# A change to a kernel

A Trainium2 kernel in Tile for eight cores. Each change is traced through the code before it is run; then its result is given, and at the end why.

## The inputs

From the reference program:

~~~python
D_MODEL = 1024
BATCH = 1
SEQ = 1024
DEPTH = 1
DEC_BATCH = 1
DEC_SEQ = 512
PAST_LEN = 128
ATTN_WIDTH = D_MODEL // 2
CONV_WIDTH = D_MODEL - ATTN_WIDTH
HEAD_DIM = 64
N_HEADS = ATTN_WIDTH // HEAD_DIM
N_KV_HEADS = 2
KV_GROUP = N_HEADS // N_KV_HEADS
KV_WIDTH = N_KV_HEADS * HEAD_DIM
IN_WIDTH = ATTN_WIDTH + 2 * KV_WIDTH + 2 * CONV_WIDTH
CONV_K = 31
GRID_W = 64
ROPE_THETA = 10000.0
AXIS_DIM = HEAD_DIM // 2
Q_BLOCK = 128
N_EXPERTS = 16
EXPERT_FF = 2 * D_MODEL
CAPACITY_FACTOR = 2
EPS = 1e-6
kernel_name = "hymba_attn_conformer_ec_moe_encoder"
_drawn_inputs = setup_float32
def setup_float32(seed: int = 0) -> dict:
    key = jax.random.key(0)
    ks = jax.random.split(key, 20)
    f32 = jnp.float32
    def nrm(k, shape, scale):
        return jax.random.normal(k, shape, f32) * scale
    def gain(k, shape):
        return 1.0 + 0.02 * jax.random.normal(k, shape, f32)
    return {
        "x_prompt": nrm(ks[0], (BATCH, SEQ, D_MODEL), 1.0),
        "x_sample": nrm(ks[1], (DEC_BATCH, DEC_SEQ, D_MODEL), 1.0),
        "attn_norm_g": gain(ks[2], (DEPTH, D_MODEL)),
        "w_in": nrm(ks[3], (DEPTH, D_MODEL, IN_WIDTH), D_MODEL ** -0.5),
        "q_norm_g": gain(ks[4], (DEPTH, HEAD_DIM)),
        "k_norm_g": gain(ks[5], (DEPTH, HEAD_DIM)),
        "conv_dw_w": nrm(ks[6], (DEPTH, CONV_K, CONV_WIDTH), CONV_K ** -0.5),
        "conv_dw_b": nrm(ks[7], (DEPTH, CONV_WIDTH), 0.02),
        "conv_ln_g": gain(ks[8], (DEPTH, CONV_WIDTH)),
        "conv_ln_b": nrm(ks[9], (DEPTH, CONV_WIDTH), 0.02),
        "attn_out_g": gain(ks[10], (DEPTH, ATTN_WIDTH)),
        "conv_out_g": gain(ks[11], (DEPTH, CONV_WIDTH)),
        "w_out": nrm(ks[12], (DEPTH, D_MODEL, D_MODEL), D_MODEL ** -0.5),
        "ffn_norm_g": gain(ks[13], (DEPTH, D_MODEL)),
        "w_router": nrm(ks[14], (DEPTH, D_MODEL, N_EXPERTS), D_MODEL ** -0.5),
        "w_gate": nrm(ks[15], (DEPTH, N_EXPERTS, D_MODEL, EXPERT_FF), D_MODEL ** -0.5),
        "w_up": nrm(ks[16], (DEPTH, N_EXPERTS, D_MODEL, EXPERT_FF), D_MODEL ** -0.5),
        "w_down": nrm(ks[17], (DEPTH, N_EXPERTS, EXPERT_FF, D_MODEL), EXPERT_FF ** -0.5),
    }
def setup_float32(seed=0):
    import zlib
    import numpy as np
    out = dict(_drawn_inputs(seed))
    spreads = {}
    factors = {'q_norm_g': 4.269,
     'k_norm_g': 3.853,
     'conv_ln_g': 4.043,
     'conv_ln_b': 4.695,
     'attn_out_g': 4.389,
     'conv_out_g': 4.23,
     'ffn_norm_g': 4.272}
    for name, (base, spread) in spreads.items():
        noise = np.random.default_rng([zlib.crc32(name.encode()), seed]).standard_normal(out[name].shape)
        drawn = base * np.exp(spread * noise) if base else spread * noise
        out[name] = __import__('jax').numpy.asarray(drawn.astype(out[name].dtype))
    for name, factor in factors.items():
        out[name] = (out[name] * factor).astype(out[name].dtype)
    return out
def setup_inputs():
    return {k: jnp.asarray(v).astype(jnp.bfloat16) for k, v in setup_float32(0).items()}
~~~

## The kernel

This version passes the check below. Parts that the changes do not touch are left out, as marked.

~~~python
import contextlib
import numpy as np
import concourse.bass as bass
import concourse.tile as tile
from concourse import mybir
F32 = mybir.dt.float32
BF = mybir.dt.bfloat16
FP = mybir.dt.float16
ACT = mybir.ActivationFunctionType
ALU = mybir.AluOpType
AX = mybir.AxisListType
ET = mybir.EngineType
GRP = [list(range(8))]
EPS = 1e-6
# ... lines 15 to 35 left out
def _tables():
# ... lines 37 to 48 left out
    pc = np.zeros((8, 128, 8 + 256), np.float32)
# ... lines 50 to 66 left out
    return c16, c32, pc, np.arange(1024, dtype=np.float16)[None]
def kernel(tc, ins, outs):
    nc = tc.nc
    pe, dve, act, pool, sp = nc.tensor, nc.vector, nc.scalar, nc.gpsimd, nc.sync
    pid = sp.partition_id()
    xp, xs = ins["x_prompt"][0], ins["x_sample"][0]
# ... lines 73 to 77 left out
    with contextlib.ExitStack() as st:
        RG = st.enter_context(tc.tile_pool(name="RG", bufs=1))
        cst = st.enter_context(tc.tile_pool(name="cst", bufs=1))
# ... lines 81 to 83 left out
        dr = st.enter_context(tc.tile_pool(name="dr", bufs=1, space=bass.MemoryType.DRAM))
        st.enter_context(tc.manual_schedule(engines={ET.PE, ET.SP}))
        def R(shape, dt, name, kb):
            return RG.tile(shape, dt, name=name, offset=int(kb * KB))
        def T2(shape, dt, name):
            return f2.tile(shape, dt, name=name, tag="f2")
        def PS(shape, dt, name):
            return ps.tile(shape, dt, name=name, tag="b")
        def S(shape, name, dt=F32):
            n = int(np.prod(shape[1:])) * mybir.dt.size(dt)
            tag = 32 if n <= 32 else 64 if n <= 64 else 1024 if n > 512 else 512
            return sm.tile(shape, dt, name=name, tag=f"s{tag}", bufs=(24 if tag == 32 else 4))
# ... lines 96 to 107 left out
        sp.dma_start(out=x0[:], in_=xp[bass.ds(pid * 128, 128), :])
# ... lines 109 to 111 left out
        sp.dma_start(out=xt1[0:16, :], in_=xp[bass.ds((pid * 128 + 1008) % 1024, 16), :])
        sp.dma_start(out=xt1[16:32, :], in_=xp[bass.ds((pid * 128 + 128) % 1024, 16), :])
        sp.dma_start(out=xt1[32:48, :], in_=xs[bass.ds((pid * 64 + 496) % 512, 16), :])
        sp.dma_start(out=xt1[48:112, :], in_=xs[bass.ds(pid * 64, 64), :])
        sp.dma_start(out=xt1[112:128, :], in_=xs[bass.ds((pid * 64 + 64) % 512, 16), :])
        wkv = R([128, 8, 256], BF, "wkv", 24)
        sp.dma_start(out=wkv[:], in_=win[:, :, 512:768])
        pcs = cst.tile([128, 264], F32, name="pcs")
        sp.dma_start(out=pcs[:], in_=pc_t[bass.ds(pid, 1), :, :].rearrange("a p c -> (a p) c"))
        dwr = R([32, 512], BF, "dwr", 148)
        pool.memset(dwr[:], 0.0)
        act.dma_start(out=dwr[0:31, :], in_=ins["conv_dw_w"][0])
        qkg = cst.tile([128, 2, 64], BF, name="qkg")
        act.dma_start(out=qkg[:, 0, :], in_=ins["q_norm_g"][0, :].partition_broadcast(128))
# ... lines 126 to 134 stand in the diff
            if h == 0:
                sp.dma_start(out=wq[:], in_=win[:, :, 0:512])
        sp.dma_start(out=xS2[0:64, :], in_=xs[bass.ds(pid * 64, 64), :])
        sp.dma_start(out=xS2[64:128, :], in_=xs[bass.ds(pid * 64, 64), :])
        dwb = cst.tile([128, 4], BF, name="dwb")
        act.dma_start(out=dwb[:], in_=ins["conv_dw_b"][0, :].rearrange("(c p) -> p c", p=128), allow_slow_non_contiguous=True)
        gb = R([128, 4, 512], BF, "gb", 154)
        for i, nm in enumerate(("attn_out_g", "conv_out_g", "conv_ln_g", "conv_ln_b")):
            act.dma_start(out=gb[:, i, :], in_=ins[nm][0, :].partition_broadcast(128))
        gff = R([128, 1024], BF, "gff", 158)
        act.dma_start(out=gff[:], in_=ins["ffn_norm_g"][0, :].partition_broadcast(128))
        wr = cst.tile([128, 8, 16], BF, name="wr")
        act.dma_start(out=wr[:], in_=ins["w_router"][0].rearrange("(k p) e -> p k e", p=128))
        wo = R([128, 8, 1024], BF, "wo", 124)
        sp.dma_start(out=wo[:], in_=ins["w_out"][0].rearrange("(k p) c -> p k c", p=128))
        ident, iota, i32, sel = c16[:, 0:128], c16[:, 128:256], c16[:, 256:288], c16[0:32, 288:320]
        tokid = c16[:, 320:328]
        identf, tri, pair, onesf = c32[:, 0:128], c32[:, 128:256], c32[:, 256:384], c32[:, 384:512]
# ... lines 153 to 160 left out
        def load_chunk(e, i):
            kind, c = ORDER[i]
            t = R([128, 4096], BF, f"w{kind}{e}{c}", 8 * i)
            if kind == "d":
                v = t[:].rearrange("p (k c) -> p k c", k=16)
                src = ins["w_down"][0, e].rearrange("(k p) c -> p k c", p=128)[:, :, c * 256:(c + 1) * 256]
            else:
                v = t[:].rearrange("p (k c) -> p k c", k=8)
                w = ins["w_gate"] if kind == "g" else ins["w_up"]
# ... lines 170 to 177 stand in the diff
                pe.matmul(pdw[32 * j:32 * j + 32, g, :], lhsT=dwr[:, 32 * g:32 * g + 32], rhs=sel[:, 8 * j:8 * j + 8],
                          start=True, stop=True)
        Wd = R([128, 8, 16, 32], FP, "Wd", 68)
        dwp = cst.tile([128, 16, 8], F32, name="dwp")
        act.copy(dwp[:], pdw[:])
        xT = R([128, 8, 2, 256], FP, "xT", 140)
# ... lines 184 to 189 left out
        for ti, (xt, pf, xh, eng) in enumerate(((x0, pf0, xh0, dve), (xt1, pf1, xh1, pool))):
# ... lines 191 to 228 left out
        def rope(src, rows, nh, j, s, out, rs):
            T = rows.stop - rows.start
# ... lines 231 to 245 left out
        KA, KB_, VA, qA, qB = [None] * 2, [None] * 2, [None] * 2, [None] * 2, [None] * 2
        AT = 76
        KA[0] = R([128, 2, 8, 128], FP, "KA0", AT)
        KA[1] = R([128, 2, 8, 64], FP, "KA1", AT + 4)
        KB_[0] = R([68, 2, 8, 128], FP, "KB0", AT + 6)
        KB_[1] = R([68, 2, 8, 64], FP, "KB1", AT + 10)
        VA[0] = R([128, 8, 2, 129], FP, "VA0", AT + 12)
        VA[1] = R([128, 4, 2, 129], FP, "VA1", AT + 16.25)
        qA[0] = R([128, 8, 128], FP, "qA0", AT + 18.5)
        qB[0] = R([68, 8, 128], FP, "qB0", AT + 20.5)
        qA[1] = cst.tile([128, 2, 4, 64], FP, name="qA1")
        qB[1] = R([68, 2, 4, 64], FP, "qB1", AT + 22.5)
        pool.memset(KB_[0][64:68], -1.0)
        pool.memset(KB_[1][64:68], -1.0)
        pkP = PS([128, 256], F32, "pk")
        n = 0
        for hl in range(2):
# ... lines 263 to 276 stand in the diff
        pR = PS([128, 256], F32, "pR")
        for ti in range(2):
            D = S([128, 128], "D")
            dve.tensor_scalar(D[:], identf, xn_rs[:, 0:1] if ti == 0 else rsm[:], None, op0=ALU.mult)
            pe.matmul(pR[:, ti * 128:(ti + 1) * 128], lhsT=onesf, rhs=D[:], start=True, stop=True)
        dve.tensor_copy(Rb[:, 16:144], pR[:, 0:128])
        dve.tensor_copy(Rb[:, 144:256], pR[:, 144:256])
        dve.tensor_copy(Rb[:, 0:16], pR[:, 128:144])
        def k_side(s, src_k, src_v, vrows, T, rsi):
            kss = S([128, 2], "kss")
            for h in range(2):
                j2 = S([128, 64], "j2")
                act.activation(j2[0:T], src_k[:, h * 64:(h + 1) * 64], ACT.Square, accum_out=kss[0:T, h:h + 1])
            krs = S([128, 2], "krs")
            rsq(krs[0:T], kss[0:T], 1.0 / 64, eq[0:T, 1, rsi:rsi + 1], 2)
            kf = S([128, 2, 64], "kf")
            rope(src_k, slice(0, T), 2, 1, s, kf[0:T], krs[0:T])
            kh = S([128, 2, 2, 64], "kh", FP)
            kl = S([128, 2, 64], "kl", FP)
            dve.tensor_copy(kh[0:T], kf[0:T].unsqueeze(2).to_broadcast([T, 2, 2, 64]))
            dve.tensor_tensor(kl[0:T], kf[0:T], kh[0:T, :, 0, :], op=ALU.subtract)
            vf = S([128, 2, 64], "vf")
            act.activation(vf[vrows], src_v, ACT.Copy, scale=xn_rs[vrows, rsi:rsi + 1])
            vs = cst.tile([128, 2, 129], FP, name=f"vs{s}")
            pool.memset(vs[vrows, :, 64:65], 1.0)
            act.copy(vs[vrows, :, 0:64], vf[vrows])
            pool.tensor_tensor(vs[vrows, :, 65:129], vf[vrows], vs[vrows, :, 0:64], op=ALU.subtract)
            return kh, kl, vs
        def k_transpose(s, kh, kl, T):
            pka = PS([128, 2, T], FP, "pka")
            pkb = PS([64, 2, T], FP, "pkb")
            for h in range(2):
                pe.transpose(pka[:, h, :], kh[0:T, h, :, :].rearrange("p a d -> p (a d)"), ident[:T, :T])
            for h in range(2):
                pe.transpose(pkb[:, h, :], kl[0:T, h, :], ident[:T, :T])
            ka = R([128, 2, T], FP, f"ksa{s}", 152 + 0.5 * s)
            kb = R([64, 2, T], FP, f"ksb{s}", 153 + 0.5 * s)
# ... lines 314 to 348 stand in the diff
            i1 = cc.remote_dma_broadcast_einops(KA[0][:], kaP[:], remote_sem=r1, repeat="R p h t -> S p h R t")
            i2 = cc.remote_dma_broadcast_einops(KB_[0][0:64], kbP[:], remote_sem=r1, repeat="R p h t -> S p h R t")
            i3 = cc.remote_dma_broadcast_einops(VA[0][:].rearrange("p r h d -> p r (h d)"), vsP[:].rearrange("p h d -> p (h d)"),
# ... lines 352 to 384 stand in the diff
            ss = S([128, 8], "qss")
            dve.tensor_reduce(ss[:, 0:nh], sq[:].rearrange("p (h d) -> p h d", d=64), axis=AX.X, op=ALU.add)
            rs = S([128, 8], "qrs")
            rsq(rs[:, 0:nh], ss[:, 0:nh], 1.0, eq[:, 0, rsi:rsi + 1], nh)
            qf = T2([128, nh, 64], F32, "qf")
            rope(src, slice(0, 128), nh, 0, s, qf[:], rs[:, 0:nh])
            qh = T2([128, nh, 2, 64], FP, "qh")
            if s == 0:
                parts = ((slice(0, 128), slice(0, 4), 0), (slice(0, 128), slice(4, 8), 1))
            else:
                parts = ((slice(0, 64), slice(0, 4), 0), (slice(64, 128), slice(0, 4), 1))
            for rows, hs, hi in parts:
                act.copy(qh[rows, hs, hi, :], qf[rows, hs, :])
# ... lines 398 to 426 stand in the diff
                              i32.unsqueeze(1).to_broadcast([128, 16, 32]), op=ALU.mult)
        Kf = [KA[s][:].rearrange("p h r t -> p h (r t)") for s in range(2)]
        Lf = [KB_[s][:].rearrange("p h r t -> p h (r t)") for s in range(2)]
# ... lines 430 to 436 stand in the diff
                    h = g * 4 + i
                    pm = PS([128, 512], F32, "pm")
# ... lines 439 to 463 stand in the diff
        dve.tensor_tensor(nm[:], mx[:, 0], mx[:, 1], op=ALU.max)
        def max_rows(g):
            pn = PS([128, 128], FP, "pn")
            pe.transpose(pn[64:68, :], nm[:, g * 4:(g + 1) * 4], ident, tile_position=(0, 64))
            dve.tensor_tensor(qB[0][64:68, g * 4:(g + 1) * 4, :], pn[64:68, :].unsqueeze(1).to_broadcast([4, 4, 128]),
                              pcs[64:68, 1:5].unsqueeze(2).to_broadcast([4, 4, 128]), op=ALU.mult)
        def scores(g, r):
            p = PS([128, 512], F32, "pst")
            pe.matmul(p[:], lhsT=Kf[0][:, g, r * 128:(r + 1) * 128],
                      rhs=qA[0][:, g * 4:(g + 1) * 4, :].rearrange("p h t -> p (h t)"), start=True, stop=False)
            pe.matmul(p[:], lhsT=Lf[0][0:68, g, r * 128:(r + 1) * 128],
                      rhs=qB[0][0:68, g * 4:(g + 1) * 4, :].rearrange("p h t -> p (h t)"), start=False, stop=True)
# ... lines 476 to 486 left out
        at = [T2([128, 512], F32, "at") for _ in range(2)]
# ... lines 488 to 493 left out
        def pass1_s():
            for ip in range(2):
                for g in range(2):
                    pm = PS([128, 512], F32, "pm")
                    rows = slice(64 * g, 64 * g + 64)
                    pe.matmul(pm[:], lhsT=qA[1][rows, g, 2 * ip:2 * ip + 2, :].rearrange("p i t -> p (i t)"),
                              rhs=Kf[1][rows, g, :], start=True, stop=True)
                    dve.reduce_max(mxs[:, g, ip:ip + 1], pm[:], axis=AX.X)
        def max_rows_s(g):
            pn = PS([128, 128], FP, "pn")
            pe.transpose(pn[64:66, :], mxs[:, g, :], ident, tile_position=(0, 64))
            dve.tensor_tensor(qB[1][64:66, g].rearrange("p (a b) t -> p a (b t)", a=2), pn[64:66, :].unsqueeze(1).to_broadcast([2, 2, 128]),
                              pcs[64:66, 5:7].unsqueeze(2).to_broadcast([2, 2, 128]), op=ALU.mult)
        def scores_s(g, r):
            p = PS([128, 256], F32, "pst")
            pe.matmul(p[:], lhsT=Kf[1][:, g, r * 128:(r + 1) * 128], rhs=qA[1][:, g].rearrange("p i t -> p (i t)"),
                      start=True, stop=False)
            pe.matmul(p[:], lhsT=Lf[1][0:66, g, r * 128:(r + 1) * 128], rhs=qB[1][0:66, g].rearrange("p i t -> p (i t)"),
                      start=False, stop=True)
            act.activation(PTs[:, r, g, :], p[:], ACT.Exp)
        povs = [None, None]
        def pv_s(g):
            povs[g] = PS([128, 2, 65], F32, "pov")
            n = 0
            for r in range(4):
                for ip in range(2):
                    for hl in range(2):
                        w = 65 if hl == 0 else 64
                        pe.matmul(povs[g][:, ip, 0:w], lhsT=PTs[:, r, g, ip * 128:(ip + 1) * 128],
                                  rhs=VA[1][:, r, g, 65 * hl:65 * hl + w], start=n == 0, stop=n == 15, skip_group_check=True)
                        n += 1
            rc = S([128, 2], "rc")
            dve.reciprocal(rc[:], povs[g][:, :, 64])
            for i2 in range(2):
                rows = slice(64 * i2, 64 * i2 + 64)
                o = at[1][0:64, g * 256:(g + 1) * 256].rearrange("p (a b d) -> p a b d", a=2, b=2)[:, :, i2, :]
# ... lines 530 to 539 stand in the diff
            dve.bn_aggr(mv[:T], st6[:T])
            rl = S([128, 1], "rl")
            rsq(rl[:T], mv[:T, 1:2], 1.0, EPS, 1)
            z = T2([128, 512], F32, "z")
            dve.tensor_scalar(z[:T], pcv[:T], mv[:T, 0:1], rl[:T], op0=ALU.subtract, op1=ALU.mult)
            pool.tensor_tensor(z[:T], z[:T], gb[:T, 2, :], op=ALU.mult)
            pool.tensor_tensor(z[:T], z[:T], gb[:T, 3, :], op=ALU.add)
            tz = T2([128, 512], F32, "tz")
            act.activation(tz[:T], z[:T], ACT.Tanh, scale=0.5)
            dve.scalar_tensor_tensor(z[:T], tz[:T], 1.0, z[:T], op0=ALU.add, op1=ALU.mult)
            return z
        def split_norm(s, v, gi, eps):
            T = 128 if s == 0 else 64
            ss = S([128, 1], "ss")
            junk = T2([128, 512], BF, "junk")
            act.activation(junk[:T], v[:T], ACT.Square, accum_out=ss[:T])
            rs = S([128, 1], "rs")
            rsq(rs[:T], ss[:T], 1.0 / 512, eps, 1)
            dve.scalar_tensor_tensor(v[:T], v[:T], rs[:T], gb[:T, gi, :], op0=ALU.mult, op1=ALU.mult)
            o = T2([128, 2, 512], FP, "hl")
# ... lines 560 to 566 stand in the diff
            for hl in range(2):
                for k in range(4):
                    pe.transpose(pa[:, hl * 4 + k, :], o[:T, hl, k * 128:(k + 1) * 128], ident[:T, :T])
            (act.copy if j == 0 else dve.tensor_copy)(mT[s][:, 8 * j:8 * j + 8, :], pa[:])
        cz = [conv_post(0), None]
# ... lines 572 to 606 stand in the diff
            for hl in range(2):
# ... lines 608 to 613 stand in the diff
                for k in range(4):
# ... lines 615 to 622 stand in the diff
            T = 128 if s == 0 else 64
            x1 = X1[s]
            W = 1024 if s == 0 else 512
            pf = T2([128, 512], F32, "pf")
            hh = [T2([128, 2, 512], FP, "hh") for _ in range(W // 512)]
            ss = S([128, 2], "ss2")
            hT = [T2([128, 8, T], FP, "hT") for _ in range(2)]
            nb = W // 512
            pfs = [pf] + [T2([128, 512], F32, "pf") for _ in range(nb - 1)]
            gv = []
            for b in range(nb):
                if s == 0:
                    dve.tensor_tensor(pfs[b][:], x1[:, b * 512:(b + 1) * 512], gff[:, b * 512:(b + 1) * 512], op=ALU.mult)
                else:
                    for v in range(2):
                        rows = slice(64 * v, 64 * v + 64)
# ... lines 639 to 681 left out
            for b in range(nb):
                act.activation(h2[:, b * 512:(b + 1) * 512], pfs[b][:], ACT.Copy, scale=rs[:])
            with tc.collective(replica_groups=GRP, shared_outs=[rowd[s][:]], sems=1, stream=f"aff{s}") as cc:
                (r,) = cc.sems
                inc = cc.remote_dma_broadcast_einops(rowd[s][:], aT[:, 0:T], remote_sem=r, rearrange="R (S a) t -> S a R t")
                cc.wait_inc(r, inc, acquire=[rowd[s][:]])
            with tc.collective(replica_groups=GRP, shared_outs=[hd[s][:]], sems=1, stream=f"h{s}") as cc:
                (r,) = cc.sems
                inc = 0
                if s == 0:
                    inc += cc.remote_dma_broadcast_einops(hd[0][:], h2[:], remote_sem=r, repeat="R p f -> S (R p) f")
                else:
                    for v in range(2):
# ... lines 695 to 716 stand in the diff
        L = cst.tile([128, 6], F32, name="L")
        LA = cst.tile([128, 8, 6], F32, name="LA")
        xg = [[R([128, 8, 128], FP, "xgP0", 96), R([128, 8, 64], FP, "xgS0", 146)],
              [R([128, 8, 128], FP, "xgP1", 98), R([128, 8, 64], FP, "xgS1", 147)]]
        ac = [R([128, 16, 128], BF, "acP", 140), R([128, 16, 64], BF, "acS", 144)]
        def rank_load(e, s):
# ... lines 723 to 725 left out
            sp.dma_start(out=col[:, 0:nt], in_=flat.rearrange("(j p) -> p j", p=128), allow_slow_non_contiguous=True)
            row = R([128, n], F32, f"row{e}{s}", 100 + 4 * e if s == 0 else 108 + 2 * e)
            sp.dma_start(out=row[:], in_=flat.partition_broadcast(128))
            return row, col
        def rank(e, s, rc):
            n, cap, nt = SQ[s]
            row, col = rc
            tg = S([128, 8, 2], "tg", FP)
# ... lines 734 to 761 left out
            else:
                rows = slice(64 * e, 64 * e + 64)
# ... lines 764 to 777 left out
        def drain(g):
            for _ in g:
                pass
        def gate_up(e, s, hooks=()):
            cap = SQ[s][1]
            per = 256 // cap
            hooks = list(hooks)
            for m0 in range(0, 16, per):
                pab = PS([128, 2, per, cap], F32, "pab")
                for j, kd in enumerate("gu"):
                    for i in range(per):
                        m = m0 + i
                        w = wch[(e, kd, m // 4)]
                        for k in range(8):
                            pe.matmul(pab[:, j, i, :], lhsT=w[:, k, (m % 4) * 128:(m % 4 + 1) * 128], rhs=xg[e][s][:, k, :],
                                      start=(j == 0 and i == 0 and k == 0), stop=(j == 1 and i == per - 1 and k == 7),
                                      skip_group_check=True)
# ... lines 795 to 804 stand in the diff
                drain(h)
        Rp = [R([128, 2, 8, 64], BF, f"Rp{e}", 148 + 2 * e) for e in range(2)]
        Rs = R([128, 2, 8, 64], BF, "Rs", 152)
        def down_p(e):
            Op = T2([128, 2, 8, 64], BF, "Op")
            for a in range(2):
                py = PS([128, 512], F32, "py")
# ... lines 812 to 816 left out
                act.copy(Op[:, a, 0:4], f[:, 0:4])
                dve.tensor_copy(Op[:, a, 4:8], f[:, 4:8])
                with tc.collective(replica_groups=GRP, shared_outs=[Rp[e][:, a]], sems=1, stream="down") as cc:
                    (r,) = cc.sems
                    i1 = cc.remote_dma_broadcast_einops(Rp[e][:, a], Op[:, a], remote_sem=r, rearrange="R p S f -> S p R f")
                    cc.wait_inc(r, i1, acquire=[Rp[e][:, a]])
                yield
        def down_s(e):
# ... lines 825 to 832 left out
            act.copy(Os[:], py[:].rearrange("p (s f) -> p s f", s=8))
            rs_ = Rs[64 * e:64 * e + 64]
            with tc.collective(replica_groups=GRP, shared_outs=[rs_], sems=1, stream="down") as cc:
                (r,) = cc.sems
                inc = 0
                for v in range(2):
                    inc += cc.remote_dma_broadcast_einops(rs_[:, v], Os[64 * v:64 * v + 64], remote_sem=r,
                                                          rearrange="R p S f -> S p R f")
# ... lines 841 to 850 stand in the diff
            (r,) = cc.sems
            inc = 0
            for a in range(2):
                inc += cc.remote_dma_broadcast_einops(XDp[:, :, a, :], X1[0][:, a * 512:(a + 1) * 512].rearrange("p (s f) -> p s f", s=8),
                                                      remote_sem=r, rearrange="R p S f -> S p R f")
# ... lines 856 to 870 stand in the diff
            cc.wait_inc(r, inc, acquire=[LA[:]])
        Gp = [R([128, 8, 1024], FP, "Gp0", 100), R([128, 8, 1024], FP, "Gp1", 124)]
        Gs = R([128, 8, 512], FP, "Gs", 116)
        def gmat(G, n, c):
            for r in range(8):
                dve.tensor_scalar(G[:, r, :], io[:, 0:n], LA[:, r, c:c + 1], LA[:, r, c + 1:c + 2], op0=ALU.is_equal, op1=ALU.mult)
# ... lines 877 to 879 left out
        accP = [PS([128, 4, 2, 64], F32, f"acc{i}") for i in range(2)]
        def combine_p(e, halves):
            for b in range(2):
                for t in range(4):
                    lo = (b * 4 + t) * 128
# ... lines 885 to 888 left out
        def out_p(a):
# ... lines 890 to 892 left out
            with tc.collective(replica_groups=GRP, shared_outs=[ya[a][:]], sems=1, stream=f"out{a}") as cc:
                (r,) = cc.sems
                inc = cc.remote_dma_broadcast_einops(ya[a][:], yb[:], remote_sem=r, repeat="R p t f -> S p t R f")
                cc.wait_inc(r, inc, acquire=[ya[a][:]])
# ... lines 897 to 914 left out
        sp.dma_start(out=xds[:], in_=xd1[:].rearrange("(t p) v f -> p t v f", p=128))
# ... lines 916 to 918 left out
        with tc.collective(replica_groups=GRP, shared_outs=[yas[:]], sems=1, stream="out2") as cc:
            (r,) = cc.sems
            inc = cc.remote_dma_broadcast_einops(yas[:].rearrange("p t v r f -> p (t v) r f"), ys[:].rearrange("p t v f -> p (t v) f"),
                                                 remote_sem=r, repeat="R p g f -> S p g R f")
            cc.wait_inc(r, inc, acquire=[yas[:]])
        sp.dma_start(out=outs[1][0].rearrange("(t p) c -> p t c", p=128), in_=yas[:].rearrange("p t v r f -> p t (v r f)"))
~~~

## The check

Each version is built for the chip and then run in the instruction-level simulator with its race detector on. The run must end, and the outputs must be finite and agree with the reference within bounds. A version can fail by a data race, a semaphore race, a deadlock, NaN or inf, wrong values, a read of memory that it has not written, or a refusal by the build. The simulator fills memory that was never written with NaN and refuses most reads of bytes that still belong to an earlier tile. Tile gives a tile its slot at its first write; tiles of one tag take their slots in the order in which the code first writes them, while other ready work may be reordered; a deadlock over slots is found when the kernel is built.

## Change 1, to the kernel above

~~~diff
--- before.py
+++ after.py
@@ -126,9 +126,9 @@
         act.dma_start(out=qkg[:, 1, :], in_=ins["k_norm_g"][0, :].partition_broadcast(128))
         c32 = cst.tile([128, 512], F32, name="c32")
         act.dma_start(out=c32[:], in_=c32_t[:, :])
-        wcv = R([128, 8, 512], BF, "wcv", 28)
-        wcg = R([128, 8, 512], BF, "wcg", 36)
-        wq = R([128, 8, 512], BF, "wq", 44)
+        wcv = R([128, 8, 512], BF, "wcv", 36)
+        wcg = R([128, 8, 512], BF, "wcg", 44)
+        wq = R([128, 8, 512], BF, "wq", 28)
         for h in range(2):
             sp.dma_start(out=wcv[:, :, h * 256:(h + 1) * 256], in_=win[:, :, 768 + h * 256:768 + (h + 1) * 256])
             sp.dma_start(out=wcg[:, :, h * 256:(h + 1) * 256], in_=win[:, :, 1280 + h * 256:1280 + (h + 1) * 256])
@@ -170,8 +170,6 @@
                 src = w[0, e].rearrange("(k p) c -> p k c", p=128)[:, :, c * 512:(c + 1) * 512]
             sp.dma_start(out=v, in_=src)
             wch[(e, kind, c)] = v
-        for i in range(3):
-            load_chunk(0, i)
         pdw = PS([128, 16, 8], F32, "pdw")
         for g in range(16):
             for j in range(4):
@@ -263,14 +261,6 @@
             for k in range(8):
                 pe.matmul(pkP[:], lhsT=xT[:, k, hl, 16:144], rhs=wkv[:, k, :], start=n == 0, stop=n == 15)
                 n += 1
-        pkS = PS([128, 128], F32, "pk")
-        n = 0
-        for hl in range(2):
-            for k in range(8):
-                for v in range(2):
-                    pe.matmul(pkS[64 * v:64 * v + 64, :], lhsT=xT[:, k, hl, 176:240], rhs=wkv[:, k, v * 128:(v + 1) * 128],
-                              start=n == 0, stop=n == 15)
-                n += 1
         Rb = cst.tile([128, 256], F32, name="Rb")
         rsm = S([128, 1], "rsm")
         dve.tensor_tensor(rsm[:], xn_rs[:, 1:2], hmask, op=ALU.mult)
@@ -314,35 +304,47 @@
             dve.tensor_copy(ka[:], pka[:])
             act.copy(kb[:], pkb[:])
             return ka, kb
+        CW = ((0, 160, 128), (160, 96, 64))
         conv_pc = {}
-        def conv_proj(c):
+        def conv_proj(s, c):
+            lo, w, _ = CW[s]
             pc = PS([128, 2, 256], F32, "pc")
-            for j, w in enumerate((wcv, wcg)):
+            for j, wt in enumerate((wcv, wcg)):
                 n = 0
                 for hl in range(2):
                     for k in range(8):
-                        pe.matmul(pc[:, j, :], lhsT=w[:, k, c * 128:(c + 1) * 128], rhs=xT[:, k, hl, :],
+                        pe.matmul(pc[:, j, 0:w], lhsT=wt[:, k, c * 128:(c + 1) * 128], rhs=xT[:, k, hl, lo:lo + w],
                                   start=n == 0, stop=n == 15)
                         n += 1
-            conv_pc[c] = pc
-        Uhl = R([128, 4, 2, 256], FP, "Uhl", 148)
-        ud = dr.tile([512, 2, 256], FP, name="ud")
-        def glu(c):
-            pc = conv_pc[c]
-            a = S([128, 256], "ga")
-            dve.tensor_tensor(a[:], pc[:, 1, :], Rb[:], op=ALU.mult)
-            th = S([128, 256], "th")
+            conv_pc[s, c] = pc
+        Uhl = [R([128, 4, 2, 160], FP, "Uhl0", 148), R([128, 4, 2, 96], FP, "Uhl1", 150.5)]
+        ud = [dr.tile([512, 320], FP, name="ud0"), dr.tile([512, 192], FP, name="ud1")]
+        USH = [R([128, 16, 316], FP, "USH0", 52), R([128, 16, 188], FP, "USH1", 52 + 10112 / 1024)]
+        def glu(s, c):
+            lo, w, _ = CW[s]
+            pc = conv_pc[s, c]
+            a = S([128, w], "ga")
+            dve.tensor_tensor(a[:], pc[:, 1, 0:w], Rb[:, lo:lo + w], op=ALU.mult)
+            th = S([128, w], "th")
             act.activation(th[:], a[:], ACT.Tanh, scale=0.5)
-            cr = S([128, 256], "cr")
-            dve.tensor_tensor(cr[:], pc[:, 0, :], Rb[:], op=ALU.mult)
-            u = S([128, 256], "u")
+            cr = S([128, w], "cr")
+            dve.tensor_tensor(cr[:], pc[:, 0, 0:w], Rb[:, lo:lo + w], op=ALU.mult)
+            u = S([128, w], "u")
             dve.scalar_tensor_tensor(u[:], th[:], 1.0, cr[:], op0=ALU.add, op1=ALU.mult)
-            act.copy(Uhl[:, c, 0, :], u[:])
-            dve.tensor_tensor(Uhl[:, c, 1, :], u[:], Uhl[:, c, 0, :], op=ALU.subtract)
-            act.dma_start(out=ud[c * 128:(c + 1) * 128], in_=Uhl[:, c])
+            act.copy(Uhl[s][:, c, 0, :], u[:])
+            dve.tensor_tensor(Uhl[s][:, c, 1, :], u[:], Uhl[s][:, c, 0, :], op=ALU.subtract)
+            sp.dma_start(out=ud[s][c * 128:(c + 1) * 128], in_=Uhl[s][:, c].rearrange("p a t -> p (a t)"))
+            n = 2 * w - 4
+            src = ud[s][c * 128:(c + 1) * 128].rearrange("(g c) x -> c g x", c=32)
+            for j in range(4):
+                sp.dma_start(out=USH[s][32 * j:32 * j + 32, 4 * c:4 * c + 4, :], in_=src[:, :, j + 1:j + 1 + n])
         khP, klP, vsP = k_side(0, pkP[:, 0:128], pkP[:, 128:256], slice(0, 128), 128, 0)
-        khS, klS, vsS = k_side(1, pkS[0:64, :], pkS[64:128, :], slice(64, 128), 64, 2)
-        conv_proj(0)
+        pqP = PS([128, 512], F32, "pq")
+        n = 0
+        for hl in range(2):
+            for k in range(8):
+                pe.matmul(pqP[:], lhsT=xT[:, k, hl, 16:144], rhs=wq[:, k, :], start=n == 0, stop=n == 15)
+                n += 1
         kaP, kbP = k_transpose(0, khP, klP, 128)
         with tc.collective(replica_groups=GRP, shared_outs=[KA[0][:], KB_[0][0:64], VA[0][:]], sems=2, stream="kp") as cc:
             r1, r2 = cc.sems
@@ -352,33 +354,6 @@
                                                 remote_sem=r2, repeat="R p f -> S p R f")
             cc.wait_inc(r1, i1 + i2, acquire=[KA[0][:], KB_[0][0:64]])
             cc.wait_inc(r2, i3, acquire=[VA[0][:]])
-        kaS, kbS = k_transpose(1, khS, klS, 64)
-        Vd = dr.tile([512, 258], FP, name="Vd")
-        with tc.collective(replica_groups=GRP, shared_outs=[KA[1][:], KB_[1][0:64], Vd[:]], sems=2, stream="ks") as cc:
-            r1, r2 = cc.sems
-            i1 = cc.remote_dma_broadcast_einops(KA[1][:], kaS[:], remote_sem=r1, repeat="R p h t -> S p h R t")
-            i2 = cc.remote_dma_broadcast_einops(KB_[1][0:64], kbS[:], remote_sem=r1, repeat="R p h t -> S p h R t")
-            i3 = cc.remote_dma_broadcast_einops(Vd[:], vsS[64:128].rearrange("p h d -> p (h d)"),
-                                                remote_sem=r2, repeat="R p f -> S (R p) f")
-            cc.wait_inc(r1, i1 + i2, acquire=[KA[1][:], KB_[1][0:64]])
-            cc.wait_inc(r2, i3, acquire=[Vd[:]])
-        act.dma_start(out=VA[1][:].rearrange("p j h d -> p j (h d)"), in_=Vd[:].rearrange("(j p) f -> p j f", p=128))
-        glu(0)
-        pqP = PS([128, 512], F32, "pq")
-        n = 0
-        for hl in range(2):
-            for k in range(8):
-                pe.matmul(pqP[:], lhsT=xT[:, k, hl, 16:144], rhs=wq[:, k, :], start=n == 0, stop=n == 15)
-                n += 1
-        conv_proj(1)
-        pqS = PS([128, 256], F32, "pq")
-        n = 0
-        for hl in range(2):
-            for k in range(8):
-                for v in range(2):
-                    pe.matmul(pqS[64 * v:64 * v + 64, :], lhsT=xT[:, k, hl, 176:240], rhs=wq[:, k, v * 256:(v + 1) * 256],
-                              start=n == 0, stop=n == 15)
-                n += 1
         def q_side(s, src, nh, rsi):
             sq = T2([128, nh * 64], F32, "sq")
             act.activation(sq[:], src, ACT.Square)
@@ -398,29 +373,60 @@
                 dve.tensor_tensor(qh[rows, hs, 1 - hi, :], qf[rows, hs, :], qh[rows, hs, hi, :], op=ALU.subtract)
             return qh
         qhP = q_side(0, pqP[:], 8, 0)
-        glu(1)
-        conv_proj(2)
-        qhS = q_side(1, pqS[:], 4, 2)
-        glu(2)
+        conv_proj(0, 0)
+        glu(0, 0)
+        conv_proj(0, 1)
+        glu(0, 1)
+        load_chunk(0, 0)
+        conv_proj(0, 2)
+        glu(0, 2)
         pqa = PS([128, 8, 128], FP, "pqa")
         for h in range(8):
             pe.transpose(pqa[:, h, :], qhP[:, h].rearrange("p a d -> p (a d)"), ident)
         dve.tensor_copy(qA[0][:], pqa[:])
         act.copy(qB[0][0:64, 0:4, :], pqa[0:64, 0:4, :])
         act.copy(qB[0][0:64, 4:8, :], pqa[64:128, 4:8, :])
-        conv_proj(3)
-        pqb = PS([128, 4, 2, 64], FP, "pqb")
-        for h in range(4):
-            pe.transpose(pqb[:, h].rearrange("p g t -> p (g t)"), qhS[:, h].rearrange("p a d -> p (a d)"), ident)
-        dve.tensor_copy(qA[1][:], pqb[:].rearrange("p i g t -> p g i t"))
-        act.copy(qB[1][0:64, 0], pqb[0:64, :, 0, :])
-        act.copy(qB[1][0:64, 1], pqb[64:128, :, 1, :])
-        glu(3)
-        USH = R([128, 2, 16, 252], FP, "USH", 52)
-        for j in range(4):
-            for hl in range(2):
-                act.dma_start(out=USH[32 * j:32 * j + 32, hl],
-                              in_=ud[:].rearrange("(g c) h t -> h c g t", c=32)[hl][:, :, j + 1:j + 253])
+        conv_proj(0, 3)
+        glu(0, 3)
+        load_chunk(0, 1)
+        load_chunk(0, 2)
+        pkS = PS([128, 128], F32, "pk")
+        n = 0
+        for hl in range(2):
+            for k in range(8):
+                for v in range(2):
+                    pe.matmul(pkS[64 * v:64 * v + 64, :], lhsT=xT[:, k, hl, 176:240], rhs=wkv[:, k, v * 128:(v + 1) * 128],
+                              start=n == 0, stop=n == 15)
+                n += 1
+        pqS = PS([128, 256], F32, "pq")
+        n = 0
+        for hl in range(2):
+            for k in range(8):
+                for v in range(2):
+                    pe.matmul(pqS[64 * v:64 * v + 64, :], lhsT=xT[:, k, hl, 176:240], rhs=wq[:, k, v * 256:(v + 1) * 256],
+                              start=n == 0, stop=n == 15)
+                n += 1
+        khS, klS, vsS = k_side(1, pkS[0:64, :], pkS[64:128, :], slice(64, 128), 64, 2)
+        qhS = q_side(1, pqS[:], 4, 2)
+        load_chunk(0, 3)
+        Vd = dr.tile([512, 258], FP, name="Vd")
+        def kq_s():
+            kaS, kbS = k_transpose(1, khS, klS, 64)
+            with tc.collective(replica_groups=GRP, shared_outs=[KA[1][:], KB_[1][0:64], Vd[:]], sems=2, stream="ks") as cc:
+                r1, r2 = cc.sems
+                i1 = cc.remote_dma_broadcast_einops(KA[1][:], kaS[:], remote_sem=r1, repeat="R p h t -> S p h R t")
+                i2 = cc.remote_dma_broadcast_einops(KB_[1][0:64], kbS[:], remote_sem=r1, repeat="R p h t -> S p h R t")
+                i3 = cc.remote_dma_broadcast_einops(Vd[:], vsS[64:128].rearrange("p h d -> p (h d)"),
+                                                    remote_sem=r2, repeat="R p f -> S (R p) f")
+                cc.wait_inc(r1, i1 + i2, acquire=[KA[1][:], KB_[1][0:64]])
+                cc.wait_inc(r2, i3, acquire=[Vd[:]])
+            sp.dma_start(out=VA[1][:].rearrange("p j h d -> p j (h d)"), in_=Vd[:].rearrange("(j p) f -> p j f", p=128))
+            pqb = PS([128, 4, 2, 64], FP, "pqb")
+            for h in range(4):
+                pe.transpose(pqb[:, h].rearrange("p g t -> p (g t)"), qhS[:, h].rearrange("p a d -> p (a d)"), ident)
+            dve.tensor_copy(qA[1][:], pqb[:].rearrange("p i g t -> p g i t"))
+            act.copy(qB[1][0:64, 0], pqb[0:64, :, 0, :])
+            act.copy(qB[1][0:64, 1], pqb[64:128, :, 1, :])
         for tg in range(8):
             eng = pool if tg % 2 else dve
             eng.tensor_tensor(Wd[:, tg], dwp[:, :, tg].unsqueeze(2).to_broadcast([128, 16, 32]),
@@ -430,7 +436,7 @@
         mx = cst.tile([128, 2, 8], F32, name="mx")
         dwbf = cst.tile([128, 4], F32, name="dwbf")
         dve.tensor_copy(dwbf[:], dwb[:])
-        CV = R([128, 4, 224], F32, "CV", 120)
+        CV = [R([128, 4, 128], F32, "CV0", 120), R([128, 4, 64], F32, "CV1", 122)]
         def pass1(i):
             for b in range(2):
                 for g in range(2):
@@ -439,25 +445,28 @@
                     rows = slice(64 * g, 64 * g + 64)
                     pe.matmul(pm[:], lhsT=qA[0][rows, h, :], rhs=Kf[0][rows, g, b * 512:(b + 1) * 512], start=True, stop=True)
                     dve.reduce_max(mx[:, b, h:h + 1], pm[:], axis=AX.X)
-        def conv(c):
-            po = PS([128, 224], F32, "po")
+        def conv(s, c):
+            _, w, T = CW[s]
+            po = PS([128, 128], F32, "po")
             n = 0
             for tg in range(8):
                 for hl in range(2):
                     for gg in range(4):
                         g = 4 * c + gg
-                        pe.matmul(po[32 * gg:32 * gg + 32, :], lhsT=Wd[:, tg, g, :], rhs=USH[:, hl, g, 4 * tg:4 * tg + 224],
+                        o = hl * w + 4 * tg
+                        pe.matmul(po[32 * gg:32 * gg + 32, 0:T], lhsT=Wd[:, tg, g, :], rhs=USH[s][:, g, o:o + T],
                                   start=n == 0, stop=n == 15)
                     n += 1
-            act.activation(CV[:, c, :], po[:], ACT.Identity, bias=dwbf[:, c:c + 1], scale=0.5)
+            act.activation(CV[s][:, c, :], po[:, 0:T], ACT.Identity, bias=dwbf[:, c:c + 1], scale=0.5)
+        kq_s()
         pass1(0)
+        conv(0, 0)
         pass1(1)
-        conv(0)
+        conv(0, 1)
         pass1(2)
-        conv(1)
+        conv(0, 2)
         pass1(3)
-        conv(2)
-        conv(3)
+        conv(0, 3)
         PT = [R([128, 8, 512], FP, f"PT{g}", 100 + 8 * g) for g in range(2)]
         PTs = R([128, 4, 2, 256], FP, "PTs", 116)
         nm = S([128, 8], "nm", FP)
@@ -530,10 +539,9 @@
                 dve.tensor_tensor(o, povs[g][rows, :, 0:64], rc[rows].unsqueeze(2).to_broadcast([64, 2, 64]), op=ALU.mult)
         def conv_post(s):
             T = 128 if s == 0 else 64
-            off = 0 if s == 0 else 160
             pcv = PS([128, 512], F32, "pcv")
             for c in range(4):
-                pe.transpose(pcv[:T, c * 128:(c + 1) * 128], CV[:, c, off:off + T], identf)
+                pe.transpose(pcv[:T, c * 128:(c + 1) * 128], CV[s][:, c, :], identf)
             st6 = S([128, 6], "st6")
             mv = S([128, 2], "mv")
             dve.bn_stats(st6[:T], pcv[:T])
@@ -560,7 +568,7 @@
             act.copy(o[:T, 0], v[:T])
             dve.tensor_tensor(o[:T, 1], v[:T], o[:T, 0], op=ALU.subtract)
             return o
-        mT = [R([128, 16, 128], FP, "mT0", 144), R([128, 16, 64], FP, "mT1", 152)]
+        mT = [R([128, 16, 128], FP, "mT0", 76), R([128, 16, 64], FP, "mT1", 152)]
         def mix_T(s, o, j):
             T = 128 if s == 0 else 64
             pa = PS([128, 8, T], FP, "pa")
@@ -572,35 +580,23 @@
         max_rows(0)
         for r in range(8):
             scores(0, r)
-        pass1_s()
         max_rows(1)
         co0 = split_norm(0, cz[0], 1, 4 * EPS)
         for r in range(8):
             scores(1, r)
             pv(0, r)
         att_out(0)
-        max_rows_s(0)
-        max_rows_s(1)
         mix_T(0, co0, 1)
         for r in range(8):
             pv(1, r)
-            if r % 2 == 0:
-                scores_s(0, r // 2)
         att_out(1)
         ao0 = split_norm(0, at[0], 0, EPS)
-        for r in range(4):
-            scores_s(1, r)
-        cz[1] = conv_post(1)
-        pv_s(0)
-        pv_s(1)
-        xrP = R([128, 1024], BF, "xrP", 140)
+        xrP = R([128, 1024], BF, "xrP", 82)
+        xrS = R([128, 512], BF, "xrS", 84)
         sp.dma_start(out=xrP[:], in_=xp[bass.ds(pid * 128, 128), :])
-        xrS = R([128, 512], BF, "xrS", 142)
         for v in range(2):
             sp.dma_start(out=xrS[64 * v:64 * v + 64, :], in_=xs[bass.ds(pid * 64, 64), v * 512:(v + 1) * 512])
-        for i in range(3, 12):
-            load_chunk(0, i)
-        X1 = [R([128, 1024], F32, "X1p", 148), R([128, 512], F32, "X1s", 152)]
+        X1 = [R([128, 1024], F32, "X1p", 112), R([128, 512], F32, "X1s", 152)]
         pmP = [PS([128, 512], F32, "pmP") for _ in range(2)]
         n = 0
         for hh in range(2):
@@ -608,6 +604,10 @@
                 for k in range(4):
                     pe.matmul(pmP[hh][:], lhsT=mT[0][:, 8 + hl * 4 + k, :], rhs=wo[:, 4 + k, hh * 512:(hh + 1) * 512],
                               start=(hl == 0 and k == 0), stop=False)
+        conv_proj(1, 0)
+        glu(1, 0)
+        conv_proj(1, 1)
+        glu(1, 1)
         mix_T(0, ao0, 0)
         for hh in range(2):
             for hl in range(2):
@@ -615,8 +615,6 @@
                     pe.matmul(pmP[hh][:], lhsT=mT[0][:, hl * 4 + k, :], rhs=wo[:, k, hh * 512:(hh + 1) * 512],
                               start=False, stop=(hl == 1 and k == 3))
             dve.tensor_tensor(X1[0][:, hh * 512:(hh + 1) * 512], pmP[hh][:], xrP[:, hh * 512:(hh + 1) * 512], op=ALU.add)
-        co1 = split_norm(1, cz[1], 1, 4 * EPS)
-        ao1 = split_norm(1, at[1], 0, EPS)
         rowd = [dr.tile([2, 8, 128], F32, name="rd0"), dr.tile([2, 8, 64], F32, name="rd1")]
         hd = [dr.tile([1024, 1024], FP, name="hd0"), dr.tile([512, 1024], FP, name="hd1")]
         def router(s):
@@ -695,22 +693,42 @@
                         inc += cc.remote_dma_broadcast_einops(hd[1][:, v * 512:(v + 1) * 512], h2[64 * v:64 * v + 64, :],
                                                               remote_sem=r, repeat="R p f -> S (R p) f")
                 cc.wait_inc(r, inc, acquire=[hd[s][:]])
-        mix_T(1, co1, 1)
-        mix_T(1, ao1, 0)
-        pmS = PS([128, 512], F32, "pmS")
-        n = 0
-        for j, (kk, wk) in enumerate(((8, 4), (0, 0))):
-            for hl in range(2):
-                for k in range(4):
-                    for v in range(2):
-                        pe.matmul(pmS[64 * v:64 * v + 64, :], lhsT=mT[1][:, kk + hl * 4 + k, :],
-                                  rhs=wo[:, wk + k, v * 512:(v + 1) * 512], start=n == 0, stop=n == 15)
-                    n += 1
+        conv_proj(1, 2)
+        glu(1, 2)
+        conv_proj(1, 3)
+        glu(1, 3)
         router(0)
-        for v in range(2):
-            rows = slice(64 * v, 64 * v + 64)
-            dve.tensor_tensor(X1[1][rows], pmS[rows], xrS[rows], op=ALU.add)
-        router(1)
+        def sample_1():
+            pass1_s()
+            max_rows_s(0)
+            max_rows_s(1)
+            for r in range(4):
+                scores_s(0, r)
+            for r in range(4):
+                scores_s(1, r)
+            for c in range(4):
+                conv(1, c)
+            cz[1] = conv_post(1)
+            pv_s(0)
+            pv_s(1)
+        def sample_2():
+            co1 = split_norm(1, cz[1], 1, 4 * EPS)
+            ao1 = split_norm(1, at[1], 0, EPS)
+            mix_T(1, co1, 1)
+            mix_T(1, ao1, 0)
+            pmS = PS([128, 512], F32, "pmS")
+            n = 0
+            for j, (kk, wk) in enumerate(((8, 4), (0, 0))):
+                for hl in range(2):
+                    for k in range(4):
+                        for v in range(2):
+                            pe.matmul(pmS[64 * v:64 * v + 64, :], lhsT=mT[1][:, kk + hl * 4 + k, :],
+                                      rhs=wo[:, wk + k, v * 512:(v + 1) * 512], start=n == 0, stop=n == 15)
+                        n += 1
+            for v in range(2):
+                rows = slice(64 * v, 64 * v + 64)
+                dve.tensor_tensor(X1[1][rows], pmS[rows], xrS[rows], op=ALU.add)
+            router(1)
         SQ = ((1024, 128, 8), (512, 64, 4))
         io = cst.tile([128, 1024], FP, name="io")
         sp.dma_start(out=io[:], in_=io_t[0:1, :].rearrange("a n -> (a n)").partition_broadcast(128))
@@ -795,10 +813,11 @@
                 sl = S([128, per, cap], "sl")
                 act.activation(sl[:], pab[:, 0], ACT.Silu)
                 dve.tensor_tensor(ac[s][:, m0:m0 + per, :], sl[:], pab[:, 1], op=ALU.mult)
-                while hooks:
+                left = 3
+                while hooks and left:
                     try:
                         next(hooks[0])
-                        break
+                        left -= 1
                     except StopIteration:
                         hooks.pop(0)
             for h in hooks:
@@ -841,10 +860,17 @@
                 cc.wait_inc(r, inc, acquire=[rs_])
         rl = {}
         rl[0, 0] = rank_load(0, 0)
+        sample_1()
+        rank00 = rank(0, 0, rl[0, 0])
+        for _ in range(4):
+            next(rank00)
+        sample_2()
+        drain(rank00)
         rl[0, 1] = rank_load(0, 1)
         rl[1, 0] = rank_load(1, 0)
         rl[1, 1] = rank_load(1, 1)
-        drain(rank(0, 0, rl[0, 0]))
+        for i in range(4, 12):
+            load_chunk(0, i)
         XDp = R([128, 8, 2, 64], F32, "XDp", 154)
         xd1 = dr.tile([512, 2, 64], F32, name="xd1")
         with tc.collective(replica_groups=GRP, shared_outs=[XDp[:], xd1[:]], sems=1, stream="res") as cc:
@@ -856,15 +882,15 @@
                 inc += cc.remote_dma_broadcast_einops(xd1[:, a, :], X1[1][64 * a:64 * a + 64].rearrange("p (s f) -> p s f", s=8),
                                                       remote_sem=r, rearrange="R p S f -> S (R p) f")
             cc.wait_inc(r, inc, acquire=[XDp[:], xd1[:]])
-        gate_up(0, 0, [rank(0, 1, rl[0, 1])])
+        gate_up(0, 0, [rank(0, 1, rl[0, 1]), rank(1, 0, rl[1, 0]), rank(1, 1, rl[1, 1])])
         drain(down_p(0))
-        gate_up(0, 1, [rank(1, 0, rl[1, 0])])
+        gate_up(0, 1)
         for i in range(8):
             load_chunk(1, i)
         down_s(0)
         for i in range(8, 12):
             load_chunk(1, i)
-        gate_up(1, 0, [rank(1, 1, rl[1, 1])])
+        gate_up(1, 0)
         with tc.collective(replica_groups=GRP, shared_outs=[LA[:]], sems=1, stream="lists") as cc:
             (r,) = cc.sems
             inc = cc.remote_dma_broadcast_einops(LA[:], L[:], remote_sem=r, repeat="R p f -> S p R f")
~~~

### Trace

1. Hunks in order.
 - wcv, wcg, wq move to 36, 44, 28 KB.
 - The early load of chunks 0..2 goes away.
 - pkS moves later.
 - conv_proj, glu, Uhl, ud and USH are split by sequence, and their DMAs move from act to sp.
 - pqP moves up. The sample K and Q work moves into `kq_s`, and chunks 0..3 load between.
 - CV and conv are split.
 - mT0, xrP, xrS, X1p move to 76, 82, 84, 112.
 - Sample attention, conv and router go into `sample_1` and `sample_2`, with four steps of `rank00` between.
 - Chunks 4..11 load later, and gate_up takes three hook steps per trip, with all remaining ranks in gate_up(0,0).

2. Do the moved weights collide with chunk loads? wq is 28-36 and wkv 24-28; chunk 3 is 24-32. `load_chunk(0, 3)` is written after pkS and pqS, the last readers of wkv and wq. Chunks 0..2 fill 0-24, used by no other tile between the old load point and the new ones. Chunks 4..6 cover 32-56 (wq, wcv, wcg, start of USH0). They are written after conv_proj(1,3) and conv(1,3). Closed.

3. Are USH and ud indexed correctly? USH0 takes 16*316*2 = 10112 bytes and USH1 16*188*2 = 6016. 52 KB plus 16128 bytes ends at 67.75, below Wd at 68. In `glu(0, c)`, n = 2*160-4 = 316, and j = 3 reads columns 4..319 of 320. For s = 1, n = 188 and j = 3 reads 4..191 of 192. In conv(0), the last trip has o = 160+28 = 188 and ends at 316. For hl = 0, o = 28 with x = 127 and j = 3 gives source column 159, still in the high half. For s = 1, 28+63+4 = 95 of 96. The old reader of sample tokens began at column 160 of the 224 in CV, which equals `lo`. Values agree.

4. Does every USH element get written before conv? Each glu(s,c) writes groups 4c..4c+3 for j 0..3, 32 partitions each, so 128 partitions. conv(s,c) reads g = 4c+gg. conv(0,c) follows all glu(0,*); conv(1,c) in `sample_1` follows glu(1,3). The read of ud after its write is on one SP queue. The Trainium skill's DMA page says the same queue does not order a dependent DMA, only the completion semaphore. Both accesses go through the DRAM tile `ud[s]`, so the tracked read-after-write puts in that wait. Manual scheduling fixes order on SP but does not take the access off the tile. Closed.

5. Are PSUM groups sound? `pc[:, j, 0:w]` holds two groups one after the other in one bank; the second start clears bits only, after the first group is complete, and no add follows on the first. `po[32*gg:...]` uses four separate quadrants, each starting at n = 0. pmP stays open across conv_proj(1,0) and (1,1), but each PS tile has its own bank. Only columns 0:w and 0:T are read back, so no unwritten column is touched.

6. Do the relocated tiles destroy live data?
 - mT0 is 76-80, exactly KA0. KA0's last reader is scores(1,7), written before mix_T(0, co0, 1).
 - xrP 82-84 and xrS 84-85 lie in KB0 (82-86), also finished by scores(1,7).
 - KA1 80-82, KB1 86-88, VA1 92.25-94.27 and qB1 98.5-99.5 remain for `sample_1` and are untouched.
 - X1p 112-116 lies in PT1 (108-116), last read by pv(1,7), before the add. The rows take 100-112 and stop below it; Gp0 (100-116) is written after the "res" send reads X1p.
 - xT 140-148 lives until conv_proj(1,3); the old mT0 and xrP places there are gone. ac and xgS come later.
 - Uhl0 148-150.5 and Uhl1 150.5-152 end at ksa0's start. dwr, 148-149, is read by pdw earlier.
 - xgP0 96-98, written in rank00, overlaps qA0 and qB0, prompt only, finished.

7. Can tag slots lock? khS and klS hold two of four "s512" slots until `kq_s`. Would q_side(1) stall on these while PE waits for it? On PE, k_transpose(1) precedes the pqb transposes and needs only khS, klS and PSUM slots; pkS and pqS alone are still occupied then. So the slots free without q_side(1). glu(0) tiles have 640 bytes and go to "s1024"; glu(1) tiles have 384 and go to "s512", with at most three live: th, cr, u. at[1] gets its slot at its first write in pv_s, so the long gap since its tile() call holds nothing. f2 pressure during router(0) falls, as cz[1], co1 and ao1 are not yet made.

8. Can in-order SP and PE form a cycle? SP runs: glu(0) DMAs, chunks, the VA1 load waiting on the "ks" collective, xrP, xrS, glu(1) DMAs, io, rank_load(0,0), then the other rank loads and chunks 4..11. The collective needs k_transpose(1) on every core, which no later SP item feeds. xrP waits on scores(1,7), which needs KA0, KB0 and qB0, not VA1. conv(1,*) needs glu(1) DMAs, ahead of rank_load. rank_load(0,0) waits on router(0), whose PE work precedes. rl[0,1] waits on router(1), whose inputs come from earlier SP items. gate_up(0,0) hooks read rows already loaded before the chunks. No cycle.

9. Is sample data complete in the new order? conv_post(1) reads CV1 after conv(1,0..3); transposes of `CV[s][:, c, :]` give 64 rows into `pcv[:T]`. pass1_s and max_rows_s fill qB1 rows 64:66 before scores_s. qB1 rows 0:64 come from `kq_s`. X1s shares 152-154 with mT1, written after pmS has read it, as the tracked overlap requires. hd[1] and the sample affinities exist before rank(0,1), written after `sample_2`.

10. What about `next(rank00)` four times and the hooks? The body of `rank` is left out, so its yield count and what it holds across `sample_2` cannot be read. The hook loop tolerates StopIteration; the four bare calls do not. Moving rank(1,0) and rank(1,1) up writes xgP1 (98-100) and xgS1 (147-148), both regions by then free.

11. Operands: all new copies, tanh and tensor_tensor operations keep the engines they had; pool touches no PSUM. The DMA patterns step partitions in dim 0 only, and the USH reloads take 632 or 376 contiguous bytes.

12. No printed line leads to a fault. The riskiest new access is the per-group reload of USH from ud on SP, closed by the tracked DRAM tile and by the column bounds of step 3. The residual risk sits in the left-out rank and router lines. The forecast is a pass.

Verdict before the run: it passes the check (chance of passing: 77 in 100).

### Result

The version passed the check.

## Why change 1 passed

A near version deadlocked:

~~~text
concourse.bass_interp.DeadlockException: Deadlock detected!
Tile XDp_2456 (needed by I-2459, InstRemoteDMABroadcastHostgenTriggerAnt from kernel.py::876) is waiting for a slot of tag 'offset=157696 bytes=4096 bufs=1 align_bytes=32' of pool 'RG' (bufs=1); all of that tag's slots are held by gb_152.
Tile mT0_1156 (needed by I-1336, InstTensorCopy from kernel.py::578) is waiting for a slot of tag 'offset=147456 bytes=4096 bufs=1 align_bytes=32' of pool 'RG' (bufs=1); live tiles on the bytes of that tag's free slots: xT_235.
If the tiles on a line above must be live at the same time, raise bufs= for their tag or give some of them another tag.
[cut]
~~~

From that version to this one:

~~~diff
--- before.py
+++ after.py
@@ -569,5 +569,5 @@
             dve.tensor_tensor(o[:T, 1], v[:T], o[:T, 0], op=ALU.subtract)
             return o
-        mT = [R([128, 16, 128], FP, "mT0", 144), R([128, 16, 64], FP, "mT1", 152)]
+        mT = [R([128, 16, 128], FP, "mT0", 76), R([128, 16, 64], FP, "mT1", 152)]
         def mix_T(s, o, j):
             T = 128 if s == 0 else 64
@@ -592,7 +592,10 @@
         att_out(1)
         ao0 = split_norm(0, at[0], 0, EPS)
-        xrP = R([128, 1024], BF, "xrP", 140)
-        xrS = R([128, 512], BF, "xrS", 142)
-        X1 = [R([128, 1024], F32, "X1p", 148), R([128, 512], F32, "X1s", 152)]
+        xrP = R([128, 1024], BF, "xrP", 82)
+        xrS = R([128, 512], BF, "xrS", 84)
+        sp.dma_start(out=xrP[:], in_=xp[bass.ds(pid * 128, 128), :])
+        for v in range(2):
+            sp.dma_start(out=xrS[64 * v:64 * v + 64, :], in_=xs[bass.ds(pid * 64, 64), v * 512:(v + 1) * 512])
+        X1 = [R([128, 1024], F32, "X1p", 112), R([128, 512], F32, "X1s", 152)]
         pmP = [PS([128, 512], F32, "pmP") for _ in range(2)]
         n = 0
@@ -695,7 +698,4 @@
         conv_proj(1, 3)
         glu(1, 3)
-        sp.dma_start(out=xrP[:], in_=xp[bass.ds(pid * 128, 128), :])
-        for v in range(2):
-            sp.dma_start(out=xrS[64 * v:64 * v + 64, :], in_=xs[bass.ds(pid * 64, 64), v * 512:(v + 1) * 512])
         router(0)
         def sample_1():
~~~

The riskiest place is the new lifetime of `xT`. This change keeps it live at 140–148 KB until `conv_proj(1, 3)`, because `conv_proj(s, c)` reads `xT[:, k, hl, lo:lo + w]` for the sample sequence after prompt attention.

In the near version mT0 stood at 144, that is 147456 bytes, inside `xT`. `mix_T(0, co0, 1)`, written before `conv_proj(1, 0)`, needed that place. The message names exactly this: mT0 waits, and the live tile on its bytes is `xT_235`. PE is on a manual schedule, and the first pmP matmuls, which read `mT[0][:, 8 + hl * 4 + k, :]`, are written before `conv_proj(1, 0)`, so the later `conv_proj` matmuls that would release `xT` stand behind PE work that needs mT0.

What keeps it right is `R([128, 16, 128], FP, "mT0", 76)`: bytes 76–80 are KA0, whose last reader, `scores(1, 7)`, is written before `mix_T(0, co0, 1)`. The same edit takes xrP from 140 to 82 and xrS from 142 to 84, also out of `xT`, into KB0's place, and X1p from 148, where Uhl0 and Uhl1 stand, to 112 in PT1. It also moves the loads of xrP and xrS ahead of the X1p add that reads xrP; the near version wrote them after that add. PT1's last reader, `pv(1, 7)`, precedes the X1p add.

The XDp line (154, held by `gb_152`) is likely a consequence: gb is still needed by the stalled normalisation, and XDp keeps its offset in the passing version.

The rule, from the message, is that a tile gets its slot only when live tiles have left its bytes.

On a chip. No chip run of this version is shown, and a pass in the simulator leaves that open.

The trace in hindsight. The forecast was right. Step 6 decided it: mT0 on dead KA0, xrP and xrS on dead KB0, X1p on PT1, and `xT` live until `conv_proj(1,3)`.

Step 7's slot counts hold. kh has 2·2·64 fp16, 512 bytes, and kl has 2·64 fp16, 256 bytes, so both are tagged s512 and hold two of its four slots; kf and vf, at 512 bytes, share the tag but have their last readers inside `k_side`. In glu(1), `ga` has its last reader in the write of th, which u needs, so when u is written only th, cr and u are live.

Step 1 is too wide in "The sample K and Q work moves into `kq_s`": pkS, pqS, `k_side(1, ...)` and `q_side(1, ...)` stand outside it, and `kq_s` holds the transposes, the "ks" collective, the VA1 load and the copies into qA1 and qB1.

Step 10 rested on left-out lines of `rank`; the pass settles that its four `next` calls and the slots held across `sample_2` build and run.

To carry over. When a change makes a tile at a fixed offset live longer, list every tile placed on those bytes and first written after the prolonged tile, and check that the last read of the prolonged tile does not stand behind work that needs one of them, in the order of the manually scheduled engine.
